# A change to a kernel

A Trainium2 kernel in raw Bass. Each change is traced through the code before it is run; then its result is given, and at the end why.

## The inputs

From the reference program:

~~~python
D_MODEL = 1024
BATCH = 1
SEQ = 1024
DEPTH = 2
DEC_BATCH = 8
DEC_SEQ = 1
PAST_LEN = 1024
PAGE_SIZE = 128
N_MIXERS = 2
N_CONV_LAYERS = (DEPTH + 1) // 2
N_ATTN_LAYERS = DEPTH // 2
CONV_WIDTH = 31
N_HEADS = 16
N_KV_HEADS = 4
HEAD_DIM = D_MODEL // N_HEADS
GROUP = N_HEADS // N_KV_HEADS
ROT_DIM = HEAD_DIM // 4
ROPE_THETA = 500000.0
WINDOW = 128
BLOCK = 128
D_FF = 11 * D_MODEL // 4
FFN_CONV_WIDTH = 3
EPS = 1e-6
kernel_name = "hybrid_conformer_conv_swa_sink_convffn_step"
_drawn_inputs = setup_inputs
def setup_inputs(seed: int = 0) -> dict:
    key = jax.random.key(seed)
    ks = jax.random.split(key, 26)
    def nrm(k, shape, scale=1.0):
        return jax.random.normal(k, shape, jnp.float32) * scale
    buf = min(WINDOW, PAST_LEN)
    qkv_w = (N_HEADS + 2 * N_KV_HEADS) * HEAD_DIM
    return {
        "x_prompt": nrm(ks[0], (BATCH, SEQ, D_MODEL)),
        "x_sample": nrm(ks[1], (DEC_BATCH, DEC_SEQ, D_MODEL)),
        "state_conv": nrm(ks[2], (N_CONV_LAYERS, DEC_BATCH, CONV_WIDTH - 1, D_MODEL), 0.5),
        "cache_k": nrm(ks[3], (N_ATTN_LAYERS, DEC_BATCH, buf, N_KV_HEADS, HEAD_DIM)),
        "cache_v": nrm(ks[4], (N_ATTN_LAYERS, DEC_BATCH, buf, N_KV_HEADS, HEAD_DIM)),
        "state_ffn": nrm(ks[5], (DEPTH, DEC_BATCH, FFN_CONV_WIDTH - 1, D_FF)),
        "norm_mix": 1.0 + nrm(ks[6], (DEPTH, D_MODEL), 0.01),
        "norm_ffn": 1.0 + nrm(ks[7], (DEPTH, D_MODEL), 0.01),
        "norm_final": 1.0 + nrm(ks[8], (D_MODEL,), 0.01),
        "conv_w_pw1": nrm(ks[9], (N_CONV_LAYERS, D_MODEL, 2 * D_MODEL), D_MODEL ** -0.5),
        "conv_b_pw1": nrm(ks[10], (N_CONV_LAYERS, 2 * D_MODEL), 0.01),
        "conv_w_dw": nrm(ks[11], (N_CONV_LAYERS, CONV_WIDTH, D_MODEL), CONV_WIDTH ** -0.5),
        "conv_b_dw": nrm(ks[12], (N_CONV_LAYERS, D_MODEL), 0.01),
        "conv_ln_g": 1.0 + nrm(ks[13], (N_CONV_LAYERS, D_MODEL), 0.01),
        "conv_ln_b": nrm(ks[14], (N_CONV_LAYERS, D_MODEL), 0.01),
        "conv_w_pw2": nrm(ks[15], (N_CONV_LAYERS, D_MODEL, D_MODEL), D_MODEL ** -0.5),
        "conv_b_pw2": nrm(ks[16], (N_CONV_LAYERS, D_MODEL), 0.01),
        "attn_w_qkv": nrm(ks[17], (N_ATTN_LAYERS, D_MODEL, qkv_w), D_MODEL ** -0.5),
        "attn_sinks": nrm(ks[18], (N_ATTN_LAYERS, N_HEADS), 0.5),
        "attn_w_o": nrm(ks[19], (N_ATTN_LAYERS, N_HEADS * HEAD_DIM, D_MODEL), (N_HEADS * HEAD_DIM) ** -0.5),
        "ffn_w_in": nrm(ks[20], (DEPTH, D_MODEL, 2 * D_FF), D_MODEL ** -0.5),
        "ffn_w_dw": nrm(ks[21], (DEPTH, FFN_CONV_WIDTH, D_FF), FFN_CONV_WIDTH ** -0.5),
        "ffn_b_dw": nrm(ks[22], (DEPTH, D_FF), 0.01),
        "ffn_w_down": nrm(ks[23], (DEPTH, D_FF, D_MODEL), D_FF ** -0.5),
    }
def setup_inputs(seed=0):
    import zlib
    import numpy as np
    out = dict(_drawn_inputs(seed))
    spreads = {}
    factors = {'norm_mix': 4.711,
     'norm_ffn': 5.08,
     'norm_final': 34.863,
     'conv_b_pw1': 5.357,
     'conv_b_dw': 4.128,
     'conv_ln_g': 7.02,
     'conv_ln_b': 8.0,
     'conv_b_pw2': 4.699,
     'attn_sinks': 64.0,
     'ffn_b_dw': 8.0}
    for name, (base, spread) in spreads.items():
        noise = np.random.default_rng([zlib.crc32(name.encode()), seed]).standard_normal(out[name].shape)
        drawn = base * np.exp(spread * noise) if base else spread * noise
        out[name] = __import__('jax').numpy.asarray(drawn.astype(out[name].dtype))
    for name, factor in factors.items():
        out[name] = (out[name] * factor).astype(out[name].dtype)
    return out
~~~

## The kernel

This version passes the check below. Parts that the changes do not touch are left out, as marked.

~~~python
from contextlib import ExitStack, contextmanager
import numpy as np
import concourse.bass as bass
from concourse import mybir
F32 = mybir.dt.float32
F32R = mybir.dt.float32r
ALU = mybir.AluOpType
ACT = mybir.ActivationFunctionType
AX = mybir.AxisListType.X
P = 128
D = 1024
KT = D // P
SEQ = 1024
NS = 8
T = SEQ + NS
NCH = 3
CH = T // NCH
BANK = 512
NB = SEQ // P
F = 2816
FT = F // P
# ... lines 22 to 27 stand in the diff
GROUP = 4
# ... lines 29 to 32 left out
EPS = 1e-6
SCALE = HD ** -0.5
# ... lines 35 to 38 left out
R_MIX, R_FFN, R_FIN, R_B1, R_DW, R_BDW, R_LNG, R_LNB, R_B2 = 0, 2, 4, 5, 7, 38, 39, 40, 41
NPAR = 42
FR_W, FR_B, FR_ST, NFR = 0, 3, 4, 20
C_ID, C_ONE, C_PERM, C_SEL = 0, 128, 256, 384
# ... lines 43 to 67 left out
class Count:
    def __init__(self):
        self.n, self.turn = 0, 0
    def up(self):
        self.n += 1
        return 1
    def next(self, by=1):
        self.n += by
        return self.at()
    def at(self, back=0):
        assert self.n - back > 0, "no wait is for less than one signal"
        return self.turn + (self.n - back)
    def due(self, back=0):
        return self.n - back > 0
@contextmanager
def turns(eng, first, last, counts):
    start = {c: c.n for c in counts}
    with eng.Fori(first, last) as i:
        for c, per in counts.items():
            c.turn = (i - first) * per if first else i * per
        yield i
        for c, per in counts.items():
            assert c.n - start[c] == per, (c.n - start[c], per)
    for c, per in counts.items():
        c.turn, c.n = 0, start[c] + per * (last - first)
def build(nc, a):
    ctx = ExitStack()
    with ctx:
        def sb(name, shape, dt=F32, stack=ctx):
            return stack.enter_context(nc.sbuf_tensor(name, shape, dt))
        def sem(name):
            return ctx.enter_context(nc.semaphore(name))
# ... lines 100 to 102 left out
        CST = sb("CST", [P, NCONST])
        PAR = sb("PAR", [P, KT, NPAR])
        FPAR = sb("FPAR", [P, FT, 2 * NFR])
        TOK = sb("TOK", [P, 4, NB + 1])
# ... lines 107 to 112 stand in the diff
            GSPLIT = sb("GSPLIT", [P, 2, WKP], F32R, s)
            sb("skip_tile_4", [P, WKP], F32, s)
            DIAGB = sb("DIAGB", [P, 2, NT - NTA, P], F32R, s)
            sb("skip_tiles_6_8", [P, 4 * WKP - 2 * (NT - NTA) * P], F32, s)
            DIAGA = sb("DIAGA", [P, 2, NTA, P], F32R, s)
        WK = sb("WK", [P, 9, WKP])
        GKEEP = sb("GKEEP", [P, 2, FT, 2 + NS])
        PBLK = sb("PBLK", [P, NS, NS, NH])
        TAPLO = WK[:, 6, 256:256 + KT * NT].rearrange("p (m k) -> p m k", m=KT)
# ... lines 122 to 125 left out
        with ExitStack() as s:
            CONV = sb("CONV", [P, KT, T], F32, s)
# ... lines 128 to 140 left out
        IDR = sb("IDR", [P, P], F32R)
        PS = ctx.enter_context(nc.psum_tensor("PS", [P, 8, BANK], F32))
        IDENT, ONES, PERM = (CST[:, c:c + P] for c in (C_ID, C_ONE, C_PERM))
# ... lines 144 to 151 stand in the diff
            if isinstance(m, int):
                return PAR[:, m, r:r + 1]
            return PAR[:, bass.ds(m, 1), r:r + 1].rearrange("p a b -> p (a b)")
# ... lines 155 to 158 left out
        def tile(t, m, lo=0, hi=T):
            if isinstance(m, int):
                return t[:, m, lo:hi]
            return t[:, bass.ds(m, 1), lo:hi].rearrange("p a b -> p (a b)")
# ... lines 163 to 177 left out
        s_trr = sem("transpose_taken")
        s_mm = sem("dense_done")
        s_pr = sem("dense_taken")
        s_sq = sem("square_ready")
# ... lines 182 to 193 stand in the diff
        s_sig = sem("sigmoid_ready")
# ... lines 195 to 198 left out
        s_gh = sem("glu_hi")
# ... lines 200 to 205 stand in the diff
        s_t2 = sem("last_tap")
# ... lines 207 to 216 left out
        s_qh = sem("q_hi")
# ... lines 218 to 224 left out
        s_ptl = sem("probs_split")
# ... lines 226 to 234 left out
        up = "(k p) n -> p k n"
# ... lines 236 to 241 left out
        acc_marks = []
        GROWS = [WK[:, 6:9, :].rearrange("p a n -> p (a n)"), WK[:, 0:3, :].rearrange("p a n -> p (a n)")]
        LNSQ = [WK[:, 2, 0:T], WK[:, 5, 0:T]]
        UNITS = [(n, p, hf) for n in range(NB) for p in range(2) for hf in range(2)]
# ... lines 246 to 250 left out
        def _(sp):
            ready = Count()
# ... lines 253 to 321 left out
        def _(pool):
            started, ready, hi = Count(), Count(), Count()
            raw = [Count(), Count()]
            def split(slot, per, free):
                pool.wait_ge(s_raw[slot], raw[slot].next(per))
                if free:
                    pool.wait_ge(s_wstart, started.at())
                started.n += 1
                pool.sem_inc(s_go, 1)
                nc.gpsimd.tensor_copy(W[:, slot, 0, :], RAW[:, slot, :]).then_inc(s_hi, hi.up())
                pool.wait_ge(s_hi, hi.at())
                nc.gpsimd.tensor_tensor(W[:, slot, 1, :], RAW[:, slot, :],
                                                  W[:, slot, 0, :].bitcast(F32), ALU.subtract).then_inc(s_w, ready.up())
            def stretch(count, per=32):
                with turns(pool, 0, count // 2, {started: 2, ready: 2, hi: 2, raw[0]: per, raw[1]: per}):
                    split(0, per, True)
                    split(1, per, True)
# ... lines 339 to 345 stand in the diff
            v = nc.vector
# ... lines 347 to 349 left out
            pth, ptl = Count(), Count()
# ... lines 351 to 367 left out
            def q_lo(n, p):
                dve.wait_ge(s_qh, qh.next())
                v.tensor_tensor(QS[:, p, 1, :].rearrange("p (g n) -> p g n", g=GROUP),
                                       QA[:, p, :, n * P:(n + 1) * P],
                                       QS[:, p, 0, :].rearrange("p (g n) -> p g n", g=GROUP).bitcast(F32), ALU.subtract).then_inc(s_qs, qs.up())
            def stats(n, p, hf):
                j = 2 * p + hf
                dve.wait_ge(s_sc, sc.next())
                v.tensor_reduce(SMALL[:, hf, 0, :],
                                            PS[:, 2 * hf:2 * hf + 2, :].rearrange("p a (g n) -> p (a g) n", g=2), AX, ALU.max).then_inc(s_small, small.up())
                dve.wait_ge(s_small, small.at())
                nsink = NSINK[:, j * GROUP:(j + 1) * GROUP]
                v.scalar_tensor_tensor(SMALL[:, hf, 1, :], SMALL[:, hf, 0, :], -SCALE, nsink, ALU.mult, ALU.min).then_inc(s_nm, nm.up())
                dve.wait_ge(s_nm, nm.at())
                v.tensor_tensor(SMALL[:, hf, 2, :], SMALL[:, hf, 1, :], nsink, ALU.subtract).then_inc(s_nm, nm.up())
            def norm(n, p, hf):
# ... lines 384 to 388 left out
                v.tensor_tensor(PX[:, hf], PX[:, hf],
                                       SMALL[:, hf, 0, :].unsqueeze(2).broadcast_to((P, GROUP, 2 * P)), ALU.mult).then_inc(s_pn, pn.up())
            def probs_lo():
                dve.wait_ge(s_pth, pth.next())
# ... lines 393 to 407 stand in the diff
            dve.wait_ge(s_sm, smm.next())
            v.tensor_copy(WK[:, 4:6, 0:D], PS[:, 0:4, :].rearrange("p (a b) n -> p a (b n)", b=2)).then_inc(s_sv, sv.up())
# ... lines 410 to 472 left out
        def _(dve):
            own = Count()
            tr, trr = Count(), Count()
# ... lines 476 to 483 stand in the diff
            def split_lo(m, x, gain=None):
                dve.wait_ge(s_hh, hh.next())
                if gain is None:
                    v.tensor_tensor(htile(1, m), x, htile(0, m).bitcast(F32), ALU.subtract).then_inc(s_h, h.up())
# ... lines 488 to 493 left out
            def add_square(o):
                dve.wait_ge(s_sq, sq.next())
# ... lines 496 to 529 stand in the diff
                x = chunks(tile(X, m))
                if bias is None:
# ... lines 532 to 537 stand in the diff
            v.tensor_copy(FPAR[:, 0:12, :].rearrange("p m r -> p (m r)"), PS[:, 5, 0:12 * 2 * NFR])
            v.tensor_copy(FPAR[:, 12:FT, :].rearrange("p m r -> p (m r)"), PS[:, 6, 0:10 * 2 * NFR])
            v.tensor_copy(X[:, :, SEQ:T], PS[:, 7, 0:KT * NS].rearrange("p (m n) -> p m n", m=KT))
# ... lines 541 to 549 stand in the diff
                    dve.wait_ge(s_tr, tr.next())
                    x = X[:, bass.ds(i * 2 + o, 1), 0:SEQ].rearrange("p a (c n) -> p (a c) n", c=2)
                    v.tensor_copy(x, PS[:, 2 * o:2 * o + 2, :]).then_inc(s_trr, trr.up())
# ... lines 553 to 559 stand in the diff
            dve.wait_ge(s_taphi, 1)
            v.tensor_tensor(TAPLO, PAR[:, :, R_DW + CW - NT:R_DW + CW], TAPHI.bitcast(F32),
                            ALU.subtract).then_inc(s_taplo, 1)
# ... lines 563 to 581 stand in the diff
                                     taps.unsqueeze(1).broadcast_to((P, NS, HIST)), ALU.mult).then_inc(s_v, own.up())
                dve.wait_ge(s_v, own.at())
                v.tensor_reduce(TM[:, 240:248], TM[:, 0:240].rearrange("p (b k) -> p b k", b=NS), AX, ALU.add).then_inc(s_v, own.up())
                dve.wait_ge(s_v, own.at())
                dve.wait_ge(s_glu, glu.at())
                v.scalar_tensor_tensor(TM[:, 248:256], GL[:, HIST + SEQ:WKC], par(i, R_DW + HIST), TM[:, 240:248],
                                            ALU.mult, ALU.add).then_inc(s_v, own.up())
                dve.wait_ge(s_v, own.at())
                dve.wait_ge(s_gh, gh.next())
# ... lines 591 to 630 stand in the diff
                    c = tile(CONV, i * 2 + o)
                    v.tensor_tensor(c, c, RS, ALU.mult).then_inc(s_conv, cen.up())
                for o in range(2):
                    y.n += 1
                    dve.wait_ge(s_hh, hh.next())
# ... lines 636 to 642 left out
            g_, t2, gc, silu, m_, mh, mid = (Count() for _ in range(7))
            silu.n = y.n
# ... lines 645 to 651 stand in the diff
                def gate(s, f, adds=()):
                    dve.wait_ge(s_mm, mm.next())
# ... lines 654 to 698 left out
                acc_marks.append(acc.n)
# ... lines 700 to 706 stand in the diff
            dve.wait_ge(s_tab, 16)
            v.tensor_tensor(COS, COS, RS, ALU.mult).then_inc(s_v, own.up())
            dve.wait_ge(s_v, own.at())
            v.tensor_tensor(SIN, SIN, RS, ALU.mult).then_inc(s_v, own.up())
# ... lines 711 to 749 left out
            with turns(dve, 0, KT // 2, {mm: 2, pr: 2, sq: 2, acc: 2}) as i:
                for o in range(2):
                    x_add(i * 2 + o, o)
# ... lines 753 to 760 stand in the diff
                for part in range(2):
# ... lines 762 to 776 left out
        def _(act):
# ... lines 778 to 787 left out
            hist = a["state_conv"].rearrange("a b k d -> (a b k) d")
# ... lines 789 to 802 left out
            act.dma_start(a["new_conv_sample"][0, :, 0:HIST - 1, :], a["state_conv"][0, :, 1:HIST, :]).then_inc(s_st, 16)
            act.dma_start(a["new_ffn_sample"][:, :, 0, :], a["state_ffn"][:, :, 1, :]).then_inc(s_st, 16)
            for new, old in (("new_k_sample", "cache_k"), ("new_v_sample", "cache_v")):
                act.dma_start(a[new][0, :, 0:WIN - 1].rearrange("b w j d -> b (w j d)"),
# ... lines 807 to 821 stand in the diff
            def residual_squares():
                acc.n += 1
# ... lines 824 to 829 left out
            with turns(act, 0, KT // 2, {trr: 2, acc: 2, sq: 2}) as i:
                for o in range(2):
# ... lines 832 to 838 stand in the diff
                    F_(D_[:, 0, k, :], IDENT, ACT.Identity, scale=par(i, R_DW + CW - NT + first + k))
                    lo = TAPLO[:, bass.ds(i, 1), first + k:first + k + 1].rearrange("p a b -> p (a b)")
                    last = F_(D_[:, 1, k, :], IDENT, ACT.Identity, scale=lo)
                last.then_inc(s_diag, diag.up())
            GL, TG, SIG = (WK[:, k, :] for k in (4, 3, 5))
# ... lines 844 to 848 left out
            def conv_act(i):
                act.wait_ge(s_pr, pr.next(2))
# ... lines 851 to 873 stand in the diff
            with turns(act, 0, KT // 2, {cen: 2, h: 2, hh: 2, y: 2}) as i:
                for o in range(2):
                    act.wait_ge(s_conv, cen.next())
# ... lines 877 to 880 left out
                    F_(htile(0, i * 2 + o), LNSQ[o], ACT.Copy).then_inc(s_hh, hh.up())
            residual_squares()
            t2, gc, silu, m_, mh = (Count() for _ in range(5))
            silu.n = y.n
# ... lines 885 to 891 stand in the diff
                    F_(tile(GKEEP[:, l], f, 0, 2 + NS), GB[:, SEQ:2 + T], ACT.Copy)
                    F_(TT, GB[:, 2:2 + T], ACT.Identity, scale=fpar(f, base + FR_W + 2), bias=fpar(f, base + FR_B)).then_inc(s_t2, t2.up())
                    act.wait_ge(s_gc, gc.next())
                    F_(TT, TT, ACT.Silu).then_inc(s_silu, silu.up())
# ... lines 896 to 908 left out
                    value(1)
# ... lines 910 to 916 stand in the diff
            for p in range(2):
                F_(KR[:, 0, p, P:PADK], WK[:, K_TILE[p], 0:T], ACT.Copy).then_inc(s_kvh, kvh.up())
            F_(IDR[:, :], IDENT, ACT.Copy).then_inc(s_kvh, kvh.up())
# ... lines 920 to 934 left out
            def q_hi(n, p):
                if n > 0:
                    act.wait_ge(s_sc, 4 * (n - 1) + 2 * p + 2)
                F_(QS[:, p, 0, :].rearrange("p (g n) -> p g n", g=GROUP), QA[:, p, :, n * P:(n + 1) * P], ACT.Copy).then_inc(s_qh, qh.up())
            def exps(n, p, hf):
                j = 2 * p + hf
                act.wait_ge(s_nm, nm.next(2))
                for g in range(GROUP):
                    F_(PX[:, hf, g, :], PS[:, 2 * hf + g // 2, (g % 2) * 256:(g % 2 + 1) * 256], ACT.Exp,
                       scale=SCALE, bias=SMALL[:, hf, 1, g:g + 1], accum_out=SMALL[:, hf, 3, g:g + 1])
# ... lines 945 to 957 stand in the diff
                          PS[rows_, 6 + hf, :].rearrange("p (g n) -> p g n", g=GROUP), ACT.Copy).then_inc(s_ov, ov.up())
# ... lines 959 to 970 left out
            xg = Count()
# ... lines 972 to 978 stand in the diff
            act.dma_start(a["new_conv_sample"][0, :, HIST - 1, :], WK[HIST:HIST + NS, 5, 0:D]).then_inc(s_st, 16)
# ... lines 980 to 982 left out
        def attention_pe(pe, transpose, PASSES):
            matmul = nc.tensor.matmul
            kv, qs, sc, ex = Count(), Count(), Count(), Count()
            pn, pt, ptl = Count(), Count(), Count()
# ... lines 987 to 999 left out
            def scores(n, p, hf):
                if hf == 0:
                    pe.wait_ge(s_qs, qs.next())
                if ex.due(1):
                    pe.wait_ge(s_ex, ex.at(1))
                ex.n += 1
                rows = slice(hf * HD, (hf + 1) * HD)
                first = 0 if n == 0 else 1
                for b in range(2):
                    for g in (2 * b, 2 * b + 1):
                        for q, (kp, qp) in enumerate(PASSES):
                            out = PS[:, 2 * hf + b, (g % 2) * 256:(g % 2 + 1) * 256]
                            matmul(out, QS[rows, p, qp, g * P:(g + 1) * P],
                                   KR[rows, kp, p, n * P:n * P + 2 * P],
                                   start=(g % 2 == 0 and q == 0), stop=False, skip_group_check=True)
# ... lines 1015 to 1021 stand in the diff
                ptl.n += 1
                for s in range(2):
# ... lines 1024 to 1044 stand in the diff
            for p in range(2):
                for k in range(NS):
# ... lines 1047 to 1076 left out
        def _(pe):
            tr, trr = Count(), Count()
            mm, pr = Count(), Count()
# ... lines 1080 to 1087 stand in the diff
            def begin_group():
# ... lines 1089 to 1095 stand in the diff
                    if wait_h:
                        pe.wait_ge(s_h, h.next())
                    for q, (wp, hp) in enumerate(PASSES):
                        for c in range(NCH):
                            last = matmul(PS[:, 3 * side + c, 0:CH], W[:, slot, wp, k * P:(k + 1) * P],
                                          H[:, hp, k, c * CH:(c + 1) * CH],
# ... lines 1102 to 1109 stand in the diff
                for m in range(4):
                    begin_group()
                    side = (m + 1) % 2
                    for t in range(2):
                        for q, (wp, hp) in enumerate(PASSES):
                            for c in range(NCH):
                                last = matmul(PS[:, 3 * side + c, 0:CH],
                                              W[:, slot, wp, t * BANK + m * P:t * BANK + (m + 1) * P],
                                              MID[:, t, hp, c * CH:(c + 1) * CH],
                                              start=(t == 0 and q == 0), stop=(t == 1 and q == 2))
# ... lines 1120 to 1139 stand in the diff
            pe.wait_ge(s_const, 16)
# ... lines 1141 to 1156 left out
            for m in range(KT):
                o = m % 2
                pe.wait_ge(s_trr, trr.at(1))
                trr.n += 1
                for b in range(NB):
                    last = transpose(PS[:, 2 * o + b // 4, (b % 4) * P:(b % 4 + 1) * P], XIN[:, b, m * P:(m + 1) * P])
# ... lines 1163 to 1179 stand in the diff
                            col = CW - NT + k + c * BANK
                            last = matmul(PS[:, 6 + c, :], diagonal[:, wp, :], GSPLIT[:, gp, col:col + BANK],
                                          start=(k == 0 and q == 0), stop=(k == NT - 1 and q == 2))
                last.then_inc(s_td, td.up())
# ... lines 1184 to 1186 left out
            with turns(pe, 2, KT, {w: 2, started: 2, mm: 2, pr: 2, gs: 1, diag: 2, td: 1, tt: 1}):
                dense(0, 0)
# ... lines 1189 to 1207 stand in the diff
                    dense(0, 0)
# ... lines 1209 to 1218 left out
            def swap(side, t):
# ... lines 1220 to 1222 left out
                for c in range(NCH):
                    last = matmul(PS[:, 3 * side + c, 0:CH], PERM, WK[:, 1 + t % 2, c * CH:(c + 1) * CH],
# ... lines 1225 to 1233 stand in the diff
                swap(0, t)
                dense(1, t % 2)
# ... lines 1236 to 1238 left out
            dense(0, 0, wait_h=True)
            dense(1, 1)
            with turns(pe, 1, KT // 2, {w: 2, started: 2, mm: 2, pr: 2}):
# ... lines 1242 to 1248 stand in the diff
            last.then_inc(s_tr, tr.up())
            trr.n += 1
# ... lines 1251 to 1294 left out
~~~

## The check

Each version is built for the chip and then run in the instruction-level simulator with its race detector on. The run must end, and the outputs must be finite and agree with the reference within bounds. A version can fail by a data race, a semaphore race, a deadlock, NaN or inf, wrong values, a read of memory that it has not written, or a refusal by the build. The simulator fills memory that was never written with NaN and refuses most reads of bytes that still belong to an earlier tile. The race detector takes semaphore waits and drains, with what follows from them, as order. Queue order serves between TensorE's matmuls and transposes, except in the row-tile case below; on another engine it does not order a compute instruction's write after an earlier compute instruction's read, whatever the distance. It also counts as data races, when nothing orders them, two engines on one PSUM bank and 32-partition quadrant, reads included; two matmuls from different row tiles of one tiling mode into one bank and quadrant; and two Pool instructions in which different Q7 cores both read or both write the same 16 partitions, the cores being counted from each operand's start partition. A wait on an engine's compute instruction covers its earlier compute instructions. Most reads of SBUF or PSUM bytes last written under another tensor's name are refused, padding included.

## Change 1, to the kernel above

~~~diff
--- before.py
+++ after.py
@@ -22,6 +22,7 @@
 CW = 31
 HIST = CW - 1
 NT = 10
+NLATE = 3
 NTA = 7
 K_TILE = (6, 0)
 HD = 64
@@ -107,6 +108,7 @@
         CKEEP = sb("CKEEP", [P, KT, HIST + NS])
         NSINK = sb("NSINK", [P, NH])
         SINKC = sb("SINKC", [NH, 2])
+        EPSC = sb("EPSC", [P, 1])
         SMALL = sb("SMALL", [P, 2, 6, GROUP])
         with ExitStack() as s:
             sb("skip_tiles_0_1", [P, 2, WKP], F32, s)
@@ -144,8 +146,8 @@
         SEL = CST[:, C_SEL:C_SEL + NS]
         RS, ACC = WK[:, 0, 0:T], WK[:, 1, 0:T]
         SQ = [WK[:, 2, 0:T], WK[:, 3, 0:T]]
-        DG = WK[:, 6, 0:T]
         COS, SIN = WK[:, 7, 0:T], WK[:, 8, 0:T]
+        HISTORY = WK[:, 7:9, :].rearrange("p a n -> p (a n)")[:, 0:KT * NS * HIST]
         def chunks(ap):
             return ap.rearrange("p (c n) -> p c n", c=NCH)
         def par(m, r):
@@ -182,12 +184,12 @@
         s_acc = sem("accumulated")
         s_hh = sem("h_hi_ready")
         s_h = sem("h_ready")
-        s_tok = sem("token_sums")
-        s_tokd = sem("token_scalars_dve")
-        s_toka = sem("token_scalars_act")
-        s_dg = sem("diagonal_ready")
+        s_sum = sem("sums_done")
+        s_root = sem("roots_ready")
+        s_rec = sem("token_scale_ready")
         s_bc = sem("broadcast_done")
         s_bcr = sem("broadcast_taken")
+        s_sqd = sem("square_summed")
         s_v = sem("dve_own")
         s_a = sem("act_own")
         s_gate = sem("gate_scaled")
@@ -200,6 +202,8 @@
         s_gs = sem("glu_split")
         s_diag = sem("tap_diagonals_ready")
         s_td = sem("last_taps_done")
+        s_cs = sem("conv_summed")
+        s_rs = sem("layer_norm_scale_ready")
         s_tt = sem("last_taps_taken")
         s_conv = sem("conv_done")
         s_g = sem("gate_rows")
@@ -339,7 +343,26 @@
             split(0, 32, False)
             split(1, 32, True)
             n_ffn = 3 * FT
-            stretch(2 * KT - 2 + KT + n_ffn + 4 + KT)
+            tt, cg = Count(), Count()
+            def add_conv(i):
+                pool.wait_ge(s_tt, tt.next())
+                if tt.n > 1:
+                    pool.wait_ge(s_cs, tt.at(1))
+                nc.gpsimd.tensor_tensor(ACC, ACC, tile(CONV, i), ALU.add).then_inc(s_cs, 1)
+            split(0, 32, True)
+            split(1, 32, True)
+            split(0, 32, True)
+            split(1, 32, True)
+            add_conv(0)
+            with turns(pool, 3, KT, {started: 2, ready: 2, hi: 2, raw[0]: 32, raw[1]: 32, tt: 1}) as i:
+                split(0, 32, True)
+                split(1, 32, True)
+                add_conv(i - 2)
+            split(0, 32, True)
+            split(1, 32, True)
+            add_conv(KT - 2)
+            add_conv(KT - 1)
+            stretch(KT - 2 + n_ffn + 4 + KT)
             stretch(KT, 64)
             stretch(n_ffn)
         def attention_dve(dve):
@@ -393,15 +416,17 @@
                 v.tensor_tensor(PT[:, 1], PS[:, 4:6, :], PT[:, 0].bitcast(F32), ALU.subtract).then_inc(s_ptl, ptl.up())
             q_lo(0, 0)
             stats(*UNITS[0])
+            q_lo(0, 1)
+            stats(*UNITS[1])
             norm(*UNITS[0])
             for u in range(len(UNITS)):
-                if u + 2 < len(UNITS) and UNITS[u + 2][2] == 0:
-                    q_lo(*UNITS[u + 2][:2])
-                if u + 1 < len(UNITS):
-                    stats(*UNITS[u + 1])
-                probs_lo()
                 if u + 1 < len(UNITS):
                     norm(*UNITS[u + 1])
+                if u + 2 < len(UNITS):
+                    stats(*UNITS[u + 2])
+                probs_lo()
+                if u + 4 < len(UNITS) and UNITS[u + 4][2] == 0:
+                    q_lo(*UNITS[u + 4][:2])
             smm, sa = Count(), Count()
             Z = WK[:, 6, :]
             qb = Z[:, 0:256].rearrange("p (a b h) -> p a b h", a=2, b=NS)
@@ -476,8 +501,7 @@
             mm, pr = Count(), Count()
             sq, acc = Count(), Count()
             hh, h = Count(), Count()
-            tok, tokd, toka, dg = Count(), Count(), Count(), Count()
-            bc, bcr = Count(), Count()
+            sums, root, rec, bc, bcr = (Count() for _ in range(5))
             v = nc.vector
             def side(s):
                 return PS[:, 3 * s:3 * s + 3, 0:CH]
@@ -496,34 +520,19 @@
                 dve.wait_ge(s_acc, acc.at())
                 v.tensor_tensor(ACC, ACC, SQ[o], ALU.add).then_inc(s_acc, acc.up())
             def clear_acc():
-                if tok.due():
-                    dve.wait_ge(s_tok, tok.at())
+                if sums.due():
+                    dve.wait_ge(s_sum, sums.at())
                 v.memset(ACC, 0.0).then_inc(s_acc, acc.up())
-            def stat(norm, out):
-                dve.wait_ge(s_tok, tok.next())
-                t = TOK[:, 0, :]
-                v.tensor_scalar(TOK[:, 0, 0:NB], PS[:, 6, 0:NB], 1.0 / D, EPS if norm else 0.0, ALU.mult, ALU.add).then_inc(s_v, own.up())
-                dve.wait_ge(s_v, own.at())
-                i = v.tensor_scalar(TOK[0:NS, 0, NB:NB + 1], PS[0:NS, 6, NB:NB + 1], 1.0 / D, EPS if norm else 0.0,
-                                    ALU.mult, ALU.add)
-                i.then_inc(s_tokd, tokd.up())
-                dve.wait_ge(s_tokd, tokd.at())
-                if norm:
-                    dve.wait_ge(s_toka, toka.next())
-                    t = TOK[:, 2, :]
-                    v.reciprocal(t, TOK[:, 1, :]).then_inc(s_v, own.up())
-                    dve.wait_ge(s_v, own.at())
-                if out is None:
-                    return
-                dgb = DG[:, 0:SEQ].rearrange("p (b n) -> p b n", b=NB)
-                v.tensor_tensor(dgb, IDENT.unsqueeze(1).broadcast_to((P, NB, P)), t[:, 0:NB].unsqueeze(2).broadcast_to((P, NB, P)), ALU.mult).then_inc(s_v, own.up())
-                dve.wait_ge(s_v, own.at())
-                v.tensor_scalar(DG[0:NS, SEQ:T], IDENT[0:NS, 0:NS], t[0:NS, NB:NB + 1], None, ALU.mult).then_inc(s_dg, dg.up())
+            def token_scale():
+                dve.wait_ge(s_root, root.next())
+                v.reciprocal(TOK[:, 2, :], TOK[:, 1, :]).then_inc(s_rec, rec.up())
+            def norm_scale():
+                sums.n += 1
+                token_scale()
                 dve.wait_ge(s_bc, bc.next())
-                v.tensor_copy(out[:, 0:BANK], PS[:, 6, :]).then_inc(s_bcr, bcr.up())
-                v.tensor_copy(out[:, BANK:SEQ], PS[:, 7, :]).then_inc(s_bcr, bcr.up())
+                v.tensor_copy(RS[:, 0:SEQ].rearrange("p (c n) -> p c n", c=2), PS[:, 6:8, :]).then_inc(s_bcr, bcr.up())
                 dve.wait_ge(s_bc, bc.next())
-                v.tensor_copy(out[:, SEQ:T], PS[:, 6, 0:NS]).then_inc(s_bcr, bcr.up())
+                v.tensor_copy(RS[:, SEQ:T], PS[:, 6, 0:NS]).then_inc(s_bcr, bcr.up())
                 dve.wait_ge(s_bcr, bcr.at())
             def x_add(m, s, bias=None):
                 dve.wait_ge(s_mm, mm.next())
@@ -532,6 +541,7 @@
                     v.tensor_tensor(x, side(s), x, ALU.add).then_inc(s_pr, pr.up())
                 else:
                     v.scalar_tensor_tensor(x, side(s), bias, x, ALU.add, ALU.add).then_inc(s_pr, pr.up())
+            v.memset(EPSC[:, :], EPS)
             v.memset(TOK[:, :, :], 1.0).then_inc(s_v, own.up())
             dve.wait_ge(s_v, own.at())
             dve.wait_ge(s_tr, tr.next())
@@ -541,9 +551,7 @@
             v.tensor_scalar(NSINK[:, :], PS[:, 7, 64:64 + NH], -1.0, None, ALU.mult).then_inc(s_acc, acc.up())
             v.tensor_scalar(SINKC[:, 1:2], SINKC[:, 0:1], -1.0, None, ALU.mult)
             v.tensor_copy(PAR[:, :, :].rearrange("p m r -> p (m r)"), PS[:, 0, 0:KT * NPAR]).then_inc(s_trr, trr.up())
-            hst = WK[:, 7:9, 0:960]
-            v.tensor_copy(hst.rearrange("p a (b n) -> p a b n", b=2),
-                                  PS[:, 1:5, 0:480].rearrange("p (a b) n -> p a b n", a=2)).then_inc(s_trr, trr.up())
+            v.tensor_copy(HISTORY.rearrange("p (a n) -> p a n", a=4), PS[:, 1:5, 0:2 * NS * HIST]).then_inc(s_trr, trr.up())
             clear_acc()
             with turns(dve, 0, KT // 2, {tr: 2, trr: 2, sq: 2, acc: 2}) as i:
                 for o in range(2):
@@ -553,7 +561,7 @@
                     add_square(o)
             acc_marks.append(acc.n)
             split_x(R_MIX)
-            stat(True, RS)
+            norm_scale()
             sig, glu, tap0, gh, gs, td, tt = (Count() for _ in range(7))
             GL, TA, TG, SIG, TM = (WK[:, k, :] for k in (4, 2, 3, 5, 6))
             sig.n = tap0.n = 1
@@ -563,19 +571,32 @@
             v.memset(GL[:, 0:HIST], 0.0).then_inc(s_v, own.up())
             dve.wait_ge(s_v, own.at())
             clear_acc()
-            def conv_tile(q, o):
-                i = q * 4 + o
+            def scale_tile():
                 dve.wait_ge(s_mm, mm.next())
                 dve.wait_ge(s_v, own.at())
                 v.tensor_tensor(chunks(TA[:, 0:T]), side(0), chunks(RS), ALU.mult).then_inc(s_pr, pr.up())
                 dve.wait_ge(s_mm, mm.next())
                 dve.wait_ge(s_sig, sig.at())
                 v.tensor_tensor(chunks(TG[:, 0:T]), side(1), chunks(RS), ALU.mult).then_inc(s_pr, pr.up())
+            def conv_taps(i, lo, hi):
+                c = tile(CONV, i, 0, SEQ)
+                for k in range(lo, hi):
+                    v.scalar_tensor_tensor(c, GL[:, k:k + SEQ], par(i, R_DW + k), c, ALU.mult, ALU.add).then_inc(s_v, own.up())
+                    dve.wait_ge(s_v, own.at())
+            def finish_tile(i):
+                conv_taps(i, CW - NT - NLATE, CW - NT)
+                dve.wait_ge(s_td, td.next())
+                if isinstance(i, int):
+                    c2 = CONV[:, i, 0:SEQ].rearrange("p (c n) -> p c n", c=2)
+                else:
+                    c2 = CONV[:, bass.ds(i, 1), 0:SEQ].rearrange("p a (c n) -> p (a c) n", c=2)
+                v.tensor_tensor(c2, PS[:, 6:8, :], c2, ALU.add).then_inc(s_tt, tt.up())
+            def conv_tile(i):
                 dve.wait_ge(s_sig, sig.next())
                 dve.wait_ge(s_tap0, tap0.at())
                 v.scalar_tensor_tensor(GL[:, HIST:WKC], TA[:, 0:T], par(i, R_B1), SIG[:, 0:T], ALU.add, ALU.mult).then_inc(s_glu, glu.up())
                 n = NS * HIST
-                hist = WK[:, bass.ds(q + 7, 1), o * n:(o + 1) * n].rearrange("p a b -> p (a b)")
+                hist = HISTORY[:, i * n:(i + 1) * n] if isinstance(i, int) else HISTORY[:, bass.ds(i * n, n)]
                 taps = par_taps(i)
                 v.tensor_tensor(TM[:, 0:240].rearrange("p (b k) -> p b k", b=NS),
                                      hist.rearrange("p (b k) -> p b k", b=NS),
@@ -591,40 +612,31 @@
                 v.tensor_tensor(GSPLIT[:, 1, 0:WKC], GL[:, 0:WKC], GSPLIT[:, 0, 0:WKC].bitcast(F32), ALU.subtract).then_inc(s_gs, gs.up())
                 dve.wait_ge(s_tap0, tap0.next())
                 v.tensor_scalar(tile(CONV, i, SEQ, T), TM[:, 248:256], par(i, R_BDW), None, ALU.add).then_inc(s_v, own.up())
-                c = tile(CONV, i, 0, SEQ)
-                for k in range(1, CW - NT):
-                    v.scalar_tensor_tensor(c, GL[:, k:k + SEQ], par(i, R_DW + k), c, ALU.mult, ALU.add).then_inc(s_v, own.up())
-                    dve.wait_ge(s_v, own.at())
-                dve.wait_ge(s_td, td.next())
-                c2 = CONV[:, bass.ds(i, 1), 0:SEQ].rearrange("p a (c n) -> p (a c) n", c=2)
-                v.tensor_tensor(c2, PS[:, 6:8, :], c2, ALU.add).then_inc(s_tt, tt.up())
-                dve.wait_ge(s_tt, tt.at())
-                dve.wait_ge(s_acc, acc.at())
-                v.tensor_tensor(ACC, ACC, tile(CONV, i), ALU.add).then_inc(s_acc, acc.up())
+                conv_taps(i, 1, CW - NT - NLATE)
             def par_taps(i):
                 if isinstance(i, int):
                     return PAR[:, i, R_DW:R_DW + HIST]
                 return PAR[:, bass.ds(i, 1), R_DW:R_DW + HIST].rearrange("p a b -> p (a b)")
-            with turns(dve, 0, KT // 4, {mm: 8, pr: 8, sig: 4, glu: 4, own: 4 * (4 + CW - 1 - NT), tap0: 4, acc: 4,
-                                         gh: 4, gs: 4, td: 4, tt: 4}) as q:
-                for o in range(4):
-                    conv_tile(q, o)
-            acc_marks.append(acc.n)
+            scale_tile()
+            with turns(dve, 0, KT - 1, {mm: 2, pr: 2, sig: 1, glu: 1, own: 4 + CW - 1 - NT, tap0: 1,
+                                        gh: 1, gs: 1, td: 1, tt: 1}) as i:
+                conv_tile(i)
+                scale_tile()
+                finish_tile(i)
+            conv_tile(KT - 1)
+            finish_tile(KT - 1)
             MU = TG[:, 0:T]
-            stat(False, MU)
-            clear_acc()
+            dve.wait_ge(s_sum, sums.next())
+            v.tensor_scalar(chunks(MU), side(0), 1.0 / D, None, ALU.mult).then_inc(s_v, own.up())
+            dve.wait_ge(s_v, own.at())
             cen = Count()
-            with turns(dve, 0, KT // 2, {cen: 2, sq: 2, acc: 2}) as i:
-                for o in range(2):
-                    c = tile(CONV, i * 2 + o)
-                    v.tensor_tensor(c, c, MU, ALU.subtract).then_inc(s_conv, cen.up())
-                    if o == 1:
-                        for q in range(2):
-                            dve.wait_ge(s_sq, sq.next())
-                            dve.wait_ge(s_acc, acc.at())
-                            v.tensor_tensor(ACC, ACC, LNSQ[q], ALU.add).then_inc(s_acc, acc.up())
-            acc_marks.append(acc.n)
-            stat(True, RS)
+            with turns(dve, 0, KT, {cen: 1}) as i:
+                c = tile(CONV, i)
+                v.tensor_tensor(c, c, MU, ALU.subtract).then_inc(s_conv, cen.up())
+            sq.n += KT
+            dve.wait_ge(s_root, root.next())
+            v.reciprocal(RS, RS).then_inc(s_v, own.up())
+            dve.wait_ge(s_v, own.at())
             y = Count()
             with turns(dve, 0, KT // 2, {cen: 2, y: 2, hh: 2, h: 2}) as i:
                 for o in range(2):
@@ -645,7 +657,7 @@
             GB, TT, MM = WK[:, 4, :], WK[:, 5, 0:T], WK[:, 6, 0:T]
             def ffn(l):
                 split_x(R_FFN + l)
-                stat(True, RS)
+                norm_scale()
                 base = l * NFR
                 v.memset(GB[:, 0:2], 0.0).then_inc(s_v, own.up())
                 dve.wait_ge(s_v, own.at())
@@ -700,7 +712,7 @@
             ffn(0)
             heads = Count()
             split_x(R_MIX + 1)
-            stat(True, RS)
+            norm_scale()
             for j in range(2):
                 dve.wait_ge(s_mm, mm.next())
                 v.tensor_tensor(chunks(WK[:, 4 + j, 0:T]), side(j), chunks(RS), ALU.mult).then_inc(s_pr, pr.up())
@@ -753,8 +765,8 @@
                     add_square(o)
             acc_marks.append(acc.n)
             ffn(1)
-            stat(True, None)
-            dve.wait_ge(s_v, own.at())
+            token_scale()
+            dve.wait_ge(s_rec, rec.at())
             dve.wait_ge(s_tr, tr.next())
             v.tensor_copy(WK[0:HIST + NS, 5, 0:D], PS[0:HIST + NS, 0:2, :].rearrange("p a n -> p (a n)")).then_inc(s_trr, trr.up())
             for l in range(2):
@@ -807,15 +819,17 @@
                               a[old][0, :, 1:WIN].rearrange("b w j d -> b (w j d)")).then_inc(s_st, 16)
             own = Count()
             trr, pr, sq, acc = Count(), Count(), Count(), Count()
-            hh, h, tokd, toka = Count(), Count(), Count(), Count()
+            hh, h, sums, root = Count(), Count(), Count(), Count()
             F_ = sc_.activation
             def square(src, dst, reader_back=1):
                 act.wait_ge(s_acc, acc.at(reader_back))
                 acc.n += 1
                 F_(dst, src, ACT.Square).then_inc(s_sq, sq.up())
-            def root():
-                act.wait_ge(s_tokd, tokd.next())
-                F_(TOK[:, 1, :], TOK[:, 0, :], ACT.Sqrt).then_inc(s_toka, toka.up())
+            def roots():
+                act.wait_ge(s_sum, sums.next())
+                F_(TOK[:, 1, 0:NB], PS[:, 6, 0:NB], ACT.Sqrt, scale=1.0 / D, bias=EPSC[:, :])
+                F_(TOK[0:NS, 1, NB:NB + 1], PS[0:NS, 6, NB:NB + 1], ACT.Sqrt, scale=1.0 / D,
+                   bias=EPSC[0:NS, :]).then_inc(s_root, root.up())
             def split_x(row):
                 with turns(act, 0, KT, {hh: 1}) as m:
                     F_(htile(0, m), tile(X, m), ACT.Identity, scale=par(m, row)).then_inc(s_hh, hh.up())
@@ -832,7 +846,7 @@
                     act.wait_ge(s_trr, trr.next())
                     square(tile(X, i * 2 + o), SQ[o])
             split_x(R_MIX)
-            root()
+            roots()
             sig, glu, tap0, gh, diag, td = (Count() for _ in range(6))
             def diagonals(i, D_, first):
                 for k in range(D_.shape[2]):
@@ -851,23 +865,24 @@
                 F_(SIG[:, 0:T], TG[:, 0:T], ACT.Sigmoid, bias=par(i, R_B1 + 1)).then_inc(s_sig, sig.up())
                 act.wait_ge(s_glu, glu.next())
                 F_(GSPLIT[:, 0, 0:WKC], GL[:, 0:WKC], ACT.Copy).then_inc(s_gh, gh.up())
-                diagonals(i, DIAGB, NTA)
                 F_(tile(CKEEP, i, 0, HIST + NS), GL[:, SEQ:WKC], ACT.Copy)
                 F_(tile(CONV, i, 0, SEQ), GL[:, 0:SEQ], ACT.Identity, scale=par(i, R_DW), bias=par(i, R_BDW)).then_inc(s_tap0, tap0.up())
+                diagonals(i, DIAGB, NTA)
             with turns(act, 0, KT - 1, {pr: 2, sig: 1, glu: 1, tap0: 1, gh: 1, diag: 2, td: 1}) as i:
                 conv_act(i)
                 act.wait_ge(s_td, td.next())
                 diagonals(i + 1, DIAGA, 0)
             conv_act(KT - 1)
-            acc.n += 1 + KT
-            tokd.n += 1
-            cen = Count()
             acc.n += 1
-            with turns(act, 0, KT // 2, {cen: 2, acc: 2, sq: 2}) as i:
-                for o in range(2):
-                    act.wait_ge(s_conv, cen.next())
-                    square(tile(CONV, i * 2 + o), LNSQ[o])
-            root()
+            sums.n += 1
+            cen, sqd = Count(), Count()
+            for m in range(KT):
+                act.wait_ge(s_conv, cen.next())
+                if m >= 2:
+                    act.wait_ge(s_sqd, sqd.next())
+                F_(LNSQ[m % 2], tile(CONV, m), ACT.Square).then_inc(s_sq, sq.up())
+            act.wait_ge(s_sqd, sqd.next(2))
+            F_(chunks(RS), PS[:, 0:3, 0:CH], ACT.Sqrt, scale=1.0 / D, bias=EPSC[:, :]).then_inc(s_root, root.up())
             act.dma_start(WK[:, 7:9, 0:T], a["const_rope"].rearrange("p (a n) -> p a n", a=2)).then_inc(s_tab, 16)
             y = Count()
             h.n = KT
@@ -885,7 +900,7 @@
             GB, TT, MM = WK[:, 4, :], WK[:, 5, 0:T], WK[:, 6, 0:T]
             def ffn(l):
                 split_x(R_FFN + l)
-                root()
+                roots()
                 base = l * NFR
                 def gate(f):
                     act.wait_ge(s_pr, pr.next())
@@ -910,7 +925,7 @@
                 residual_squares()
             ffn(0)
             split_x(R_MIX + 1)
-            root()
+            roots()
             act.wait_ge(s_heads, HEADS)
             act.dma_start(WK[:, 7, 0:D], a["const_mask"]).then_inc(s_tab, 16)
             kvh = Count()
@@ -945,13 +960,15 @@
                 F_(SMALL[:, hf, 4, :], SMALL[:, hf, 2, :], ACT.Exp).then_inc(s_ex, ex.up())
             q_hi(0, 0)
             exps(*UNITS[0])
+            q_hi(0, 1)
+            exps(*UNITS[1])
             for u, (n, p, hf) in enumerate(UNITS):
-                if u + 2 < len(UNITS) and UNITS[u + 2][2] == 0:
-                    q_hi(*UNITS[u + 2][:2])
                 act.wait_ge(s_pt, pt.next())
                 F_(PT[:, 0], PS[:, 4:6, :], ACT.Copy).then_inc(s_pth, pth.up())
-                if u + 1 < len(UNITS):
-                    exps(*UNITS[u + 1])
+                if u + 4 < len(UNITS) and UNITS[u + 4][2] == 0:
+                    q_hi(*UNITS[u + 4][:2])
+                if u + 2 < len(UNITS):
+                    exps(*UNITS[u + 2])
                 act.wait_ge(s_pv, pv.next())
                 rows_ = slice(hf * HD, (hf + 1) * HD)
                 F_(QA[rows_, p, :, n * P:(n + 1) * P],
@@ -972,7 +989,7 @@
             act.wait_ge(s_acc, acc.at())
             for m in range(KT):
                 F_(X[:, m, :], X[:, m, :], ACT.Identity, scale=par(m, R_FIN)).then_inc(s_xg, xg.up())
-            root()
+            roots()
             trr.n = 2 + KT
             act.wait_ge(s_trr, trr.next(5))
             act.dma_start(a["new_conv_prompt"][0, 0], WK[0:HIST, 5, 0:D]).then_inc(s_st, 16)
@@ -1015,7 +1032,7 @@
                     last = matmul(PS[:, 2 * hf + b, :], IDR[:, :], MASK[:, first, :], start=False, stop=True,
                                   skip_group_check=True)
                 last.then_inc(s_sc, sc.up())
-            def heads(n, p, hf):
+            def turn(n, p, hf):
                 pe.wait_ge(s_pn, pn.next())
                 if ptl.due():
                     pe.wait_ge(s_ptl, ptl.at())
@@ -1024,21 +1041,23 @@
                     for g in range(GROUP):
                         last = transpose(PS[:, 4 + s, g * P:(g + 1) * P], PX[:, hf, g, s * P:(s + 1) * P])
                 last.then_inc(s_pt, pt.up())
+            def heads(n, p, hf):
                 if ov.due(1):
                     pe.wait_ge(s_ov, ov.at(1))
                 ov.n += 1
-                if ptl.due():
-                    pe.wait_ge(s_ptl, ptl.at())
+                pe.wait_ge(s_ptl, ptl.at())
                 for s in range(2):
                     vb = VR[:, :, n + s, p * P:(p + 1) * P]
                     for q, (vp, pp) in enumerate(PASSES):
                         last = matmul(PS[:, 6 + hf, :], vb[:, vp, :], PT[:, pp, s, :],
                                       start=(s == 0 and q == 0), stop=(s == 1 and q == 2))
                 last.then_inc(s_pv, pv.up())
-            scores(*UNITS[0])
+            for u in range(3):
+                scores(*UNITS[u])
             for u in range(len(UNITS)):
-                if u + 1 < len(UNITS):
-                    scores(*UNITS[u + 1])
+                turn(*UNITS[u])
+                if u + 3 < len(UNITS):
+                    scores(*UNITS[u + 3])
                 heads(*UNITS[u])
             pe.wait_ge(s_ov, ov.at())
             pe.wait_ge(s_cache, 32)
@@ -1080,8 +1099,7 @@
             w, started = Count(), Count()
             h = Count()
             acc = Count()
-            tok, tokd, dg = Count(), Count(), Count()
-            bc, bcr = Count(), Count()
+            sums, rec, bc, bcr = (Count() for _ in range(4))
             mid = Count()
             matmul = nc.tensor.matmul
             PASSES = ((0, 0), (0, 1), (1, 0))
@@ -1089,7 +1107,7 @@
                 if pr.due(1):
                     pe.wait_ge(s_pr, pr.at(1))
                 pr.n += 1
-            def dense(side, slot, wait_h=False, after=None, hook=None):
+            def dense(side, slot, wait_h=False, hooks={}):
                 pe.wait_ge(s_w, w.next())
                 begin_group()
                 for k in range(KT):
@@ -1102,8 +1120,8 @@
                                           start=(k == 0 and q == 0), stop=(k == KT - 1 and q == 2))
                             if k == 0 and q == 0 and c == 0:
                                 last.then_inc(s_wstart, started.up())
-                    if hook and k == after:
-                        hook()
+                    if k in hooks:
+                        hooks[k]()
                 last.then_inc(s_mm, mm.up())
             def down(slot):
                 pe.wait_ge(s_w, w.next())
@@ -1120,20 +1138,24 @@
                                 if m == 0 and t == 0 and q == 0 and c == 0:
                                     last.then_inc(s_wstart, started.up())
                     last.then_inc(s_mm, mm.up())
-            def token_sums(accs):
-                acc.n = accs
+            def token_sums():
+                acc.n = next(ACCS)
                 pe.wait_ge(s_acc, acc.at())
                 for b in range(NB + 1):
                     n = P if b < NB else NS
                     last = matmul(PS[0:n, 6, b:b + 1], ACC[:, b * P:b * P + n], ONES[:, 0:1], start=True, stop=True)
-                last.then_inc(s_tok, tok.up())
+                last.then_inc(s_sum, sums.up())
             def broadcast():
-                pe.wait_ge(s_dg, dg.next())
-                matmul(PS[:, 6, :], ONES, DG[:, 0:BANK], start=True, stop=True)
-                matmul(PS[:, 7, :], ONES, DG[:, BANK:SEQ], start=True, stop=True).then_inc(s_bc, bc.up())
+                pe.wait_ge(s_rec, rec.next())
+                for b in range(NB):
+                    last = matmul(PS[:, 6 + b // 4, (b % 4) * P:(b % 4 + 1) * P],
+                                  TOK[:, 2, b:b + 1].broadcast_to((P, P)), IDENT, start=True, stop=True)
+                last.then_inc(s_bc, bc.up())
+            def broadcast_samples():
                 pe.wait_ge(s_bcr, bcr.next())
-                matmul(PS[:, 6, 0:NS], ONES[0:NS, :], DG[0:NS, SEQ:T], start=True, stop=True).then_inc(s_bc, bc.up())
-                bcr.n += 2
+                matmul(PS[:, 6, 0:NS], TOK[0:NS, 2, NB:NB + 1].broadcast_to((NS, P)), IDENT[0:NS, 0:NS],
+                       start=True, stop=True).then_inc(s_bc, bc.up())
+                bcr.n += 1
             def transpose(out, in_):
                 n = in_.shape[0]
                 return nc.tensor.transpose(out, in_, IDENT[0:n, 0:n])
@@ -1163,17 +1185,18 @@
                 last.then_inc(s_tr, tr.up())
             pe.wait_ge(s_trr, trr.at())
             ACCS = iter(acc_marks)
-            dense(0, 0, wait_h=True)
-            token_sums(next(ACCS))
-            dense(1, 1, after=3, hook=broadcast)
+            dense(0, 0, wait_h=True, hooks={1: token_sums})
+            dense(1, 1, hooks={1: broadcast, 4: broadcast_samples})
             gs, diag, td, tt = (Count() for _ in range(4))
             def last_taps():
-                pe.wait_ge(s_diag, diag.next(2))
+                pe.wait_ge(s_diag, diag.next())
                 pe.wait_ge(s_gs, gs.next())
                 if tt.due():
                     pe.wait_ge(s_tt, tt.at())
                 tt.n += 1
                 for k in range(NT):
+                    if k == NTA:
+                        pe.wait_ge(s_diag, diag.next())
                     diagonal = DIAGA[:, :, k, :] if k < NTA else DIAGB[:, :, k - NTA, :]
                     for q, (wp, gp) in enumerate(PASSES):
                         for c in range(2):
@@ -1189,19 +1212,26 @@
                 last_taps()
                 dense(1, 1)
             last_taps()
-            token_sums(next(ACCS))
-            broadcast()
-            token_sums(next(ACCS))
-            broadcast()
+            pe.wait_ge(s_cs, KT)
+            for c in range(NCH):
+                last = matmul(PS[:, c, 0:CH], ONES, ACC[:, c * CH:(c + 1) * CH], start=True, stop=True)
+            last.then_inc(s_sum, sums.up())
+            sq, sqd = Count(), Count()
+            sq.n = KT
+            for m in range(KT):
+                pe.wait_ge(s_sq, sq.next())
+                for c in range(NCH):
+                    last = matmul(PS[:, c, 0:CH], ONES, LNSQ[m % 2][:, c * CH:(c + 1) * CH],
+                                  start=(m == 0), stop=(m == KT - 1))
+                last.then_inc(s_sqd, sqd.up())
             dense(0, 0, wait_h=True)
             dense(1, 1)
             with turns(pe, 1, KT // 2, {w: 2, started: 2, mm: 2, pr: 2}):
                 dense(0, 0)
                 dense(1, 1)
             def ffn():
-                dense(0, 0, wait_h=True)
-                token_sums(next(ACCS))
-                dense(1, 1, after=3, hook=broadcast)
+                dense(0, 0, wait_h=True, hooks={1: token_sums})
+                dense(1, 1, hooks={1: broadcast, 4: broadcast_samples})
                 dense(0, 0)
                 dense(1, 1)
                 with turns(pe, 1, FT // 2, {w: 6, started: 6, mm: 12, pr: 12, mid: 2}):
@@ -1225,9 +1255,8 @@
                                   start=True, stop=True)
                 last.then_inc(s_mm, mm.up())
             before = pr.n
-            dense(0, 0, wait_h=True)
-            token_sums(next(ACCS))
-            dense(1, 1, after=3, hook=broadcast)
+            dense(0, 0, wait_h=True, hooks={1: token_sums})
+            dense(1, 1, hooks={1: broadcast, 4: broadcast_samples})
             dense(0, 0)
             dense(1, 1)
             for t in range(KT):
@@ -1242,7 +1271,7 @@
                 dense(0, 0)
                 dense(1, 1)
             ffn()
-            token_sums(next(ACCS))
+            token_sums()
             pe.wait_ge(s_pr, pr.at())
             for m in range(KT):
                 last = transpose(PS[0:HIST + NS, m // 4, (m % 4) * P:(m % 4 + 1) * P], CKEEP[:, m, :])
~~~

### Trace

1. The diff, hunk by hunk.
 - `NLATE = 3` is added.
 - `EPSC` [P,1] is a new SBUF tensor.
 - `DG` goes. `HISTORY` views WK tiles 7 and 8 as one row of 1920.
 - Semaphores `s_tok`, `s_tokd`, `s_toka`, `s_dg` give way to `s_sum`, `s_root`, `s_rec`, `s_sqd`; `s_cs` and `s_rs` are added.
 - Pool: the first stretch is partly unrolled, with `add_conv` (ACC += CONV tile) between the splits.
 - Attention on DVE, ACT and PE: stats, exps and scores run further ahead; `heads` is cut into `turn` and `heads`.
 - DVE: `stat` becomes `norm_scale`/`token_scale`; the convolution is pipelined by `scale_tile`, `conv_tile`, `finish_tile`; layer norm uses sums from PSUM.
 - ACT: `roots` reads bank 6 directly; DIAGB moves behind tap 0; layer-norm squares are summed on PE.
 - PE: `dense` takes several hooks; the broadcast uses TOK columns; the conv sums go to banks 0 to 2.

2. EPSC: who writes it before ACT reads it? `v.memset(EPSC[:, :], EPS)` stands before the TOK memset on DVE. ACT's first use follows `act.wait_ge(s_sum, ...)`, which follows PE's wait on `s_acc`, signalled by later DVE instructions. A wait covers earlier DVE work, so this is ordered.

3. Bank 6 in the token norm: PE writes the sums, ACT reads them after `s_sum`, DVE takes the reciprocal after `s_root`, and PE overwrites bank 6 only after `s_rec`. The dense groups at that time use banks 0 to 5. DVE copies 6:8 after `s_bc`, and PE rewrites bank 6 after `s_bcr`. `TOK[:, 1, :]` is read whole; its unused partitions hold 1.0 from the memset. No conflict.

4. HISTORY: four runs of 480 put tile i at i*240, and `HISTORY[:, bass.ds(i * n, n)]` with n = 240 reads the same place. The rope DMA into tiles 7 and 8 comes after the layer-norm squares, which follow every history read through `s_conv`. Fine.

5. DVE convolution counts. `own` per trip is 4 (three TM operations and the sample column) plus 17 early taps (1 to 17) plus 3 late taps (18 to 20), which is 24 = 4+31-1-10. `scale_tile` runs once before the loop and 7 times in it, taking 16 `mm` and 16 `pr`. Could GL be overwritten before the late taps? `finish_tile(i)` precedes `conv_tile(i + 1)`, and each tap waits on `s_v`. ACT's reads of GL are covered by `tap0`. This closes.

6. DIAGA/DIAGB: ACT signals A(0), B(0), A(1), and so on. PE waits once before tap 0 and once at `k == NTA`, so values 2i+1 and 2i+2 match A(i) and B(i). ACT waits on `s_td` before rewriting either. Lines 1184 to 1186 are left out; eight tap rounds and 16 dense groups are what the DVE's `td` and `mm` counts consume.

7. Pool split numbering. In `split`, with `free` set, the wait is `pool.wait_ge(s_wstart, started.at())` before `started.n += 1`. So split k (from 0) waits for `s_wstart >= k`, that is, until dense k-1 has completed its first matmul; as the Trainium skill's TensorE page states that matmuls complete in program order, dense k-2 has then left the slot. The sequence is:
 - splits 0 and 1, leaving n = 2;
 - four explicit splits 2 to 5, n = 6, then `add_conv(0)`;
 - the loop i = 3 to 7, splits 6 to 15, n = 16, with `add_conv(1)` to `add_conv(5)`;
 - `split(0, 32, True)`: split 16, waits for 16;
 - `split(1, 32, True)`: split 17, waits for 17;
 - only then `add_conv(KT - 2)` and `add_conv(KT - 1)`.

8. The loop trips first. At i = 3, `tt` begins at n = 1 with turn 0, so `add_conv(1)` waits `s_tt >= 2` and `s_cs >= 1`. At i = 5 it waits 4 and 3; at i = 7, 6 and 5. `tt` 6 comes from `finish_tile(5)`, needing dense 12 and 13 only, whose weights are splits 12 and 13. These all pass. ACC was cleared before `s_tt` rose, and the sample columns of CONV are written before it too.

9. Is split 17's wait met before the last two adds? The pw1 weights are 16 tiles: 2*D_MODEL columns in 16 blocks of 128, matching DVE's 16 `mm` waits. Each `dense` increments `s_wstart` once, through `last.then_inc(s_wstart, started.up())` at k = q = c = 0. After all the pw1 denses `s_wstart` is 16. Split 16 passes on that value. The 17th increment must come from the next dense, the first pw2 block.

10. The PE stream after pw1 is `last_taps()`, then `pe.wait_ge(s_cs, KT)`, then the ONES matmuls over ACC, the eight square sums, then `dense(0, 0, wait_h=True)`. That dense is the 17th. It stands behind `s_cs >= 8`. The only increment of `s_cs` is in `add_conv`, one each, and before split 17 there have been six.

11. Could an unseen increment lift `s_wstart` to 17? An extra early increment would let split k begin when dense k-2 had merely started, with its slot still being read; the earlier version passes, so its numbering has no such surplus. `swap` and the sums signal other semaphores; `down` first comes in the FFN, later still. The old code had no such edge: there ACC was summed on DVE, so Pool could sit in its split while PE went on.

12. The circle: Pool waits at split 17 for `s_wstart >= 17`; PE waits for `s_cs >= 8`; `s_cs` 7 and 8 lie behind split 17 in Pool's own stream. DVE and ACT do not break it: DVE finishes tile 7 and stops at `s_sum`, and ACT stops at `s_conv`.

13. The rest, briefly. `scores` of u+3 waits for the exps of u+1, which use the same banks, and `turn` waits for `s_ptl`; nothing there is reached before the circle. The layer-norm sums in banks 0 to 2 likewise come after it.

14. Weighing: steps 2 to 6 close with their waits. Steps 7 to 12 give a circular wait independent of timing, met at the end of the convolution before any output is finished. The forecast is a hang, with Pool at split 17 and PE at the wait on `s_cs`.

Verdict before the run: it deadlocks (chance of passing: 3 in 100).

### Result

The version failed with a data race.

~~~text
RaceCondition: Single-core race (core 0)
WRITE(WK) without proper synchronization with prior op READ(GSPLIT) which is PE instruction #358, but this WRITE is only synchronized with PE instructions through #353.
Prior Instruction I-4339 :  PE Matmult out=[dt.float32@PS_set+3072:[[4096, 128], [1, 512]]] in=[dt.float32r@GSPLIT_set+21:[[2128, 128], [1, 512]], dt.float32r@DIAGA_set+896:[[1792, 128], [1, 128]]] start_tensor_calc=False stop_tensor_calc=False tile_size=(128, 128) tile_position=(0, 0) 
Current Instruction I-1033 : DVE TensorTensor wait:S[dve_own]>=R[DVE_tmp_1024] out=[dt.float32@WK_set+2128:[[9576, 128], [1, 1032]]] in=[dt.float32@PS_set:[[4096, 128], [512, 3], [1, 344]], dt.float32@WK_set:[[9576, 128], [1, 1032]]] op=AluOpType.mult  update:S[dense_taken]++1
~~~

## Trying a fix

The message's write starts at `WK_set+2128`. With rows of 9576/9 = 1064 elements, that is tile 2, `TA` in `scale_tile`. `GSPLIT` lies over tiles 2 and 3. The read, #358, takes `GSPLIT` at column 21 with `DIAGA_set+896`: tap 0, third pass, fifth matmul of `last_taps`. #353 is thus likely the end of the `dense(0, 0)` before it, the only PE work the `s_mm` wait covers. Moving `scale_tile()` ahead of `finish_tile(i)`, which holds the `s_td` wait, set this off; step 5 checked `GL` alone. `TG` is safe: its `s_mm` wait is for `dense(1, 1)`, behind `last_taps`. The repair can put `s_td` before `TA`; the end of `conv_tile` serves every tile and leaves the late taps behind `scale_tile`. Steps 7 to 12's circle is real too, so the final adds move before split 17.

~~~diff
--- before.py
+++ after.py
@@ -360,7 +360,7 @@
                 add_conv(i - 2)
             split(0, 32, True)
-            split(1, 32, True)
             add_conv(KT - 2)
             add_conv(KT - 1)
+            split(1, 32, True)
             stretch(KT - 2 + n_ffn + 4 + KT)
             stretch(KT, 64)
@@ -586,5 +586,4 @@
             def finish_tile(i):
                 conv_taps(i, CW - NT - NLATE, CW - NT)
-                dve.wait_ge(s_td, td.next())
                 if isinstance(i, int):
                     c2 = CONV[:, i, 0:SEQ].rearrange("p (c n) -> p c n", c=2)
@@ -614,4 +613,5 @@
                 v.tensor_scalar(tile(CONV, i, SEQ, T), TM[:, 248:256], par(i, R_BDW), None, ALU.add).then_inc(s_v, own.up())
                 conv_taps(i, 1, CW - NT - NLATE)
+                dve.wait_ge(s_td, td.next())
             def par_taps(i):
                 if isinstance(i, int):
~~~

Each `TA` write now follows `s_td` of the tile whose `GSPLIT` it replaces, and `td` still rises once per trip. `last_taps` of tile i itself waits only for `gs`, the diagonals and an earlier `tt`, and neither these nor the `s_w` and `s_pr` waits of the dense before it stand behind the new wait, so no circle arises. Pool reaches `s_cs` 8 after split 16, which needs `s_wstart` 16 only; PE then starts the dense that frees split 17. The remaining risk is a later fault in attention or left-out lines. Chance of passing: 83 in 100.

The patched version passed the check.

The pass confirms that no race or circular wait remains under this check; the patched version was not run on a chip. The moved `s_td` wait cures the race and gives up the overlap of the `TA` scaling with `last_taps`; in the loop the late taps still follow `scale_tile`. The last tile has no `scale_tile` after its `conv_tile`, so there the late taps too now wait for `last_taps`. The hang stays a recount. The reading of #353 as the dense's end was marked likely, as lines 1184 to 1186 are left out. The `s_mm` wait covers that dense and all PE work before it, not that dense alone.

## Why change 1 failed

The deciding rule comes from the check: a write must be ordered after an earlier read of the same bytes by another engine. A chip is exposed too: the Trainium skill's architecture overview calls unsynchronised concurrent access to one memory a real hazard. When DVE is already waiting on `s_mm`, it may overwrite `TA` as the taps start (not run). For the circle, the rule is that a wait cannot be met by an increment that itself stands behind that wait. In the earlier kernel the `s_td` wait stood near the end of each `conv_tile`, before the next `TA` write.

The trace in hindsight. Step 5 failed. It asked "Could GL be overwritten before the late taps?" and closed on `s_v` and `tap0`, but never asked what else lies under the `TA` and `TG` that the moved `scale_tile` writes. The `skip_tiles_0_1` line, the `GSPLIT` allocation and `GL, TA, TG, SIG, TM = (WK[:, k, :] for k in (4, 2, 3, 5, 6))` show the overlap.

Step 14 took steps 2 to 6 as closed, step 5 included, and wrongly ranked the hang first: the race occurs at an in-loop `scale_tile`, before Pool reaches split 17. The circle of steps 7 to 12 recounts correctly, but it was not run to a hang.

To carry over. When a change moves a write ahead of a semaphore wait, find every name that overlays the written bytes and check that some order made by waits or drains still places the write after every earlier read of them.
